# A change to a kernel

A Trainium2 kernel in Tile for eight cores. Each change is traced through the code before it is run; then its result is given, and at the end why.

## The inputs

From the reference program:

~~~python
D_MODEL = 1024
BATCH = 1
SEQ = 2048
DEPTH = 1
N_META = 16
MIX_WIDTH = 2 * D_MODEL
DN_HEAD_DIM = 128
DN_WIDTH = D_MODEL
DN_HEADS = DN_WIDTH // DN_HEAD_DIM
DN_CONV = 4
CHUNK = 64
SC_WIDTH = MIX_WIDTH - DN_WIDTH
SC_CONV = 3
EPS = 1e-6
SPLITS = (
    3 * DN_WIDTH,
    4 * DN_WIDTH,
    4 * DN_WIDTH + DN_HEADS,
    4 * DN_WIDTH + 2 * DN_HEADS,
    4 * DN_WIDTH + 2 * DN_HEADS + SC_WIDTH,
    4 * DN_WIDTH + 2 * DN_HEADS + 2 * SC_WIDTH,
    4 * DN_WIDTH + 2 * DN_HEADS + 3 * SC_WIDTH,
)
IN_COLS = 4 * DN_WIDTH + 2 * DN_HEADS + 4 * SC_WIDTH
kernel_name = "hymba_gdn_shortconv_hybrid"
_drawn_inputs = setup_float32
def setup_float32(seed: int = 0) -> dict:
    key = jax.random.key(0)
    ks = jax.random.split(key, 12)
    x = jax.random.normal(ks[0], (BATCH, SEQ, D_MODEL), jnp.float32)
    meta_tokens = jax.random.normal(ks[1], (N_META, D_MODEL), jnp.float32)
    norm_g = 1.0 + 0.02 * jax.random.normal(ks[2], (DEPTH, D_MODEL), jnp.float32)
    w_in = jax.random.normal(ks[3], (DEPTH, D_MODEL, IN_COLS), jnp.float32) * (D_MODEL ** -0.5)
    dn_conv_w = jax.random.normal(ks[4], (DEPTH, DN_CONV, 3 * DN_WIDTH), jnp.float32) * (DN_CONV ** -0.5)
    dn_A_log = jnp.log(jax.random.uniform(ks[5], (DEPTH, DN_HEADS), jnp.float32, 1.0, 16.0))
    dt = jnp.exp(jax.random.uniform(ks[6], (DEPTH, DN_HEADS), jnp.float32, np.log(1e-3), np.log(1e-1)))
    dn_dt_bias = dt + jnp.log(-jnp.expm1(-dt))
    dn_out_g = 1.0 + 0.02 * jax.random.normal(ks[7], (DEPTH, DN_HEAD_DIM), jnp.float32)
    sc_conv_w = jax.random.normal(ks[8], (DEPTH, SC_CONV, SC_WIDTH), jnp.float32) * (SC_CONV ** -0.5)
    w_out = jax.random.normal(ks[9], (DEPTH, MIX_WIDTH, D_MODEL), jnp.float32) * (MIX_WIDTH ** -0.5)
    final_g = 1.0 + 0.02 * jax.random.normal(ks[10], (D_MODEL,), jnp.float32)
    return {"x": x, "meta_tokens": meta_tokens, "norm_g": norm_g, "w_in": w_in,
            "dn_conv_w": dn_conv_w, "dn_A_log": dn_A_log, "dn_dt_bias": dn_dt_bias,
            "dn_out_g": dn_out_g, "sc_conv_w": sc_conv_w, "w_out": w_out, "final_g": final_g}
def setup_float32(seed=0):
    import zlib
    import numpy as np
    out = dict(_drawn_inputs(seed))
    spreads = {}
    factors = {'meta_tokens': 3.271, 'norm_g': 2.956, 'dn_out_g': 7.781, 'final_g': 2.921}
    for name, (base, spread) in spreads.items():
        noise = np.random.default_rng([zlib.crc32(name.encode()), seed]).standard_normal(out[name].shape)
        drawn = base * np.exp(spread * noise) if base else spread * noise
        out[name] = __import__('jax').numpy.asarray(drawn.astype(out[name].dtype))
    for name, factor in factors.items():
        out[name] = (out[name] * factor).astype(out[name].dtype)
    return out
def setup_inputs():
    return {k: jnp.asarray(v).astype(jnp.bfloat16) for k, v in setup_float32(0).items()}
~~~

## The kernel

This version passes the check below. Parts that the changes do not touch are left out, as marked.

~~~python
import numpy as np
import ml_dtypes
import concourse.bass as bass
from concourse import mybir
BF = mybir.dt.bfloat16
F32 = mybir.dt.float32
ALU = mybir.AluOpType
ACTF = mybir.ActivationFunctionType
GROUP = [list(range(8))]
D = 1024
NM = 16
NT = 17
POS = NT * 128
EPS = 1e-6
LEVELS = (2, 4, 8, 16, 32, 64)
NEG = -1e30
def input_shard_spec():
    return {}
def _consts():
    i = np.arange(128)
    ident = np.eye(128, dtype=np.float32)
    cum = (i[:, None] <= i[None, :]).astype(np.float32)
# ... lines 23 to 31 left out
class Sched:
    def __init__(self):
        self.t = 0.0
        self.eng = {"A": 0.0, "D": 0.0, "P": 0.0, "X": 0.0}
        self.ev = {}
        self.chains = []
    def add(self, prio, gen):
        self.chains.append([prio, 0.0, None, gen])
    def run(self):
        while self.chains:
# ... lines 42 to 56 left out
            except StopIteration:
                self.chains = [d for d in self.chains if d is not c]
                continue
            if r[0] == "wait":
                c[2] = r[1]
            elif r[0] == "sig":
# ... lines 63 to 69 left out
            else:
# ... lines 71 to 78 left out
                c[1] = now + 0.1 if r[1] else self.t
                for e, d in (r[2] if len(r) > 2 else ()):
                    self.eng[e] = max(self.eng[e], self.t) + d
def kernel(tc, ins, outs):
    nc = tc.nc
    out = outs[0]
    V, S, P, T = nc.vector, nc.scalar, nc.gpsimd, nc.tensor
    x, w_in, w_out = ins["x"], ins["w_in"], ins["w_out"]
    pid = nc.partition_id()
    cbf, cf32 = _consts()
    cbf_d = nc.inline_tensor(cbf, name="cbf")
    cf32_d = nc.inline_tensor(cf32, name="cf32")
    def after(inst, dep):
        tc.add_manual_dep(inst.ins, dep.ins.name,
                          mybir.DependencyInfo(mybir.DependencyClass.Sync, mybir.DependencyReason.DATA), reason="order")
    with (
        tc.sbuf_pool(name="big", bufs=1) as big,
        tc.sbuf_pool(name="work", bufs=2) as work,
        tc.psum_pool(name="ps", bufs=1) as ps,
    ):
        xo = big.tile([128, 2, D], BF, name="xo")
        nc.sync.dma_start(out=xo[:, 0, :], in_=x[0, bass.ds(pid * 128, 128), :])
        C = big.tile([128, cbf.shape[1]], BF, name="C")
        nc.scalar.dma_start(out=C[:, 0:512], in_=cbf_d[:, 0:512])
        pr = big.tile([24, 128], BF, name="pr")
        nc.scalar.dma_start(out=pr[0:8, :], in_=ins["norm_g"][0].rearrange("(k p) -> k p", p=128))
        nc.sync.dma_start(out=xo[:, 1, :], in_=x[0, bass.ds(pid * 128 + 1024, 128), :])
        ident = C[:, 0:128]
        strict = C[:, 128:256]
        incl = C[:, 256:384]
        m1t = C[:, 384:512]
        levm = {b: C[:, 512 + 128 * n:640 + 128 * n] for n, b in enumerate(LEVELS[:-1])}
        xm = big.tile([NM, D], BF, name="xm", tag="mixc1")
        nc.scalar.dma_start(out=xm[:], in_=ins["meta_tokens"][:, :])
        wv = w_in[0].rearrange("(k p) c -> p k c", p=128)
        wqkv = big.tile([128, 3, 8, 128], BF, name="wqkv", tag="wqkv")
        for s in (2, 1, 0):
            nc.sync.dma_start(out=wqkv[:, s], in_=wv[:, :, bass.ds(pid * 128 + s * 1024, 128)])
        cw = ins["dn_conv_w"]
        for j in range(4):
            nc.sync.dma_start(
                out=pr[8 + 3 * j:11 + 3 * j, :],
                in_=cw[0, j].rearrange("(s c) -> s c", s=3)[:, bass.ds(pid * 128, 128)],
            )
        nc.sync.dma_start(out=pr[20:23, :], in_=ins["sc_conv_w"][0, :, bass.ds(pid * 128, 128)])
        nc.sync.dma_start(out=pr[23:24, :], in_=ins["dn_out_g"][:, :])
        hd = big.tile([128, 2], BF, name="hd")
        nc.sync.dma_start(out=hd[:, 0:1], in_=ins["dn_A_log"][0:1, bass.ds(pid, 1)].to_broadcast([128, 1]))
        nc.sync.dma_start(out=hd[:, 1:2], in_=ins["dn_dt_bias"][0:1, bass.ds(pid, 1)].to_broadcast([128, 1]))
        onesf = big.tile([128, 128], F32, name="onesf")
        ones1 = big.tile([128, 1], BF, name="ones1")
        V.memset(ones1[:], 1.0)
        mhalf = big.tile([128, 4], F32, name="mhalf")
        V.memset(mhalf[:], -0.5)
        eb = big.tile([128, 1], F32, name="eb")
        V.memset(eb[:], EPS)
        hm = big.tile([128, 8, 128], BF, name="hm", tag="hm")
        V.memset(hm[:], 0.0)
        V.memset(onesf[:], 1.0)
        hmine = [big.tile([128, 8, 128], BF, name=f"hmine{i}", tag=f"hmine{i}") for i in range(2)]
        hx = [big.tile([128, 8, 8, 128], BF, name=f"hx{i}", tag=f"hx{i}") for i in range(2)]
        def rsq(a):
            p, n = a.shape
            P.tensor_scalar(a, a, EPS, None, ALU.add)
            P.tensor_tensor(a, a, mhalf[0:p, 0:n], ALU.pow)
        def stats(src, n):
            ss = work.tile([128, 1], F32, name="ss", bufs=3)
            xs = work.tile([128, D], BF, name="xs", tag="xs", bufs=3)
            S.activation(xs[:n], src, ACTF.Square, scale=1.0 / 32, accum_out=ss[:n])
            rsq(ss[:n])
            return xs, ss
        def scaled(src, n, st):
            xs, ss = st
            V.tensor_scalar(xs[:n], src, ss[:n], None, ALU.mult)
            return xs
        ms = tc.manual_schedule(engines={mybir.EngineType.PE, mybir.EngineType.DVE, mybir.EngineType.Pool})
        ms.__enter__()
        BT = ("mm", "mm", "dA", "dA", "dB", "dB")
        bank_n = [0]
        def bank(shape, name):
            tag = BT[bank_n[0] % 6]
            bank_n[0] += 1
            return ps.tile(shape, F32, name=name, tag=tag, bufs=2)
        def transp(xs, n, k0, k1):
            pt = bank([128, 4, 128], "pt")
            for k in range(k0, k1):
                T.matmul(pt[:, k - k0, 0:n], lhsT=xs[:n, k * 128:(k + 1) * 128],
                         rhs=ident[0:n, 0:n], start=True, stop=True)
            return pt
        st0 = stats(xo[:, 0, :], 128)
        st1 = stats(xo[:, 1, :], 128)
        xs0 = scaled(xo[:, 0, :], 128, st0)
        pp = ps.tile([128, 24], F32, name="pp", tag="s", bufs=1)
        T.matmul(pp[:, 0:8], lhsT=pr[0:8, :], rhs=ident[0:8, 0:8], start=True, stop=True)
        gT = big.tile([128, 8], F32, name="gT")
        V.tensor_copy(gT[:], pp[:, 0:8])
        PIECES = ((0, 0, 2), (0, 2, 5), (0, 5, 8), (1, 0, 4), (1, 4, 8))
        bc = []
        xss = {0: xs0}
        with tc.collective(replica_groups=GROUP, shared_outs=[hx[0][:], hx[1][:]], sems=len(PIECES)) as cc:
            for n, (i, k0, k1) in enumerate(PIECES):
                if i not in xss:
                    xss[i] = scaled(xo[:, i, :], 128, st1)
                pt = transp(xss[i], 128, k0, k1)
                V.tensor_tensor(hmine[i][:, k0:k1, :], pt[:, 0:k1 - k0, :],
                                gT[:, k0:k1].unsqueeze(2).to_broadcast([128, k1 - k0, 128]), ALU.mult)
                cc.remote_dma_broadcast_einops(
                    hx[i][:, :, k0:k1, :].rearrange("p r k t -> p r (k t)"),
                    hmine[i][:, k0:k1, :].rearrange("p k t -> p (k t)"),
                    remote_sem=cc.sems[n], repeat="R p c -> S p R c")
                bc.append(cc.last_trigger)
            for n, (i, k0, k1) in enumerate(PIECES):
                cc.wait_inc(cc.sems[n], 16, acquire=[hx[i][:, :, k0:k1, :]])
        prT = big.tile([128, 24], F32, name="prT")
        dog = prT[:, 23:24]
        hdf = big.tile([128, 2], F32, name="hdf")
        na = big.tile([128, 1], F32, name="na")
        def meta():
            pp = ps.tile([128, 24], F32, name="pp2", tag="s", bufs=1)
            T.matmul(pp[:], lhsT=pr[:], rhs=ident[0:24, 0:24], start=True, stop=True)
            V.tensor_copy(prT[:, 8:20], pp[:, 8:20])
            V.tensor_scalar(prT[:, 20:23], pp[:, 20:23], 0.5, None, ALU.mult)
            V.tensor_copy(prT[:, 23:24], pp[:, 23:24])
            V.tensor_copy(hdf[:], hd[:])
            S.activation(na[:], hdf[:, 0:1], ACTF.Exp)
            V.tensor_scalar(na[:], na[:], -1.0, None, ALU.mult)
            xs = scaled(xm[:], NM, stats(xm[:], NM))
            pt = ps.tile([128, 8, NM], F32, name="ptm", tag="s", bufs=1)
            for k in range(8):
                T.matmul(pt[:, k, :], lhsT=xs[:NM, k * 128:(k + 1) * 128], rhs=ident[0:NM, 0:NM], start=True, stop=True)
            V.tensor_tensor(hm[:, :, 112:128], pt[:], gT[:].unsqueeze(2).to_broadcast([128, 8, NM]), ALU.mult)
        def late(o, i_, n=2):
            after(nc.sync.dma_start(out=o, in_=i_), bc[n])
        wab = big.tile([128, 8, 16], BF, name="wab")
        late(wab[:], wv[:, :, 4096:4112], 1)
        wab1 = big.tile([128, 8, 2], BF, name="wab1")
        late(wab1[:, :, 0:1], wv[:, :, bass.ds(pid + 4096, 1)])
        late(wab1[:, :, 1:2], wv[:, :, bass.ds(pid + 4104, 1)])
        cum = big.tile([128, 128], F32, name="cum")
        late(cum[:], cf32_d[:, :])
        wz = big.tile([128, 8, 128], BF, name="wz")
        late(wz[:], wv[:, :, bass.ds(pid * 128 + 3072, 128)], 4)
        wsc = big.tile([128, 4, 8, 128], BF, name="wsc")
        for s in (1, 2, 0, 3):
            late(wsc[:, s], wv[:, :, bass.ds(pid * 128 + 4112 + s * 1024, 128)], 4)
        late(C[:, 512:], cbf_d[:, 512:], 4)
        wo = big.tile([128, 16, D], BF, name="wo")
        wov = w_out[0].rearrange("(k p) c -> p k c", p=128)
        for n in (2, 3, 0, 1):
            late(wo[:, 4 * n:4 * n + 4, :], wov[:, 4 * n:4 * n + 4, :], 4)
        fg = big.tile([128, D], BF, name="fg")
        late(fg[:], ins["final_g"][:].unsqueeze(0).to_broadcast([128, D]), 4)
        qk = big.tile([128, 2, POS], BF, name="qk")
        vT = big.tile([128, POS], BF, name="vT")
        P.memset(qk[:, :, 0:112], 0.0)
        P.memset(vT[:, 0:112], 0.0)
        pre = [big.tile([128, 3 + NM + 2048], BF, name=f"pre{s}", tag=f"pre{s}") for s in range(3)]
        for s in range(3):
            P.memset(pre[s][:, 0:3], 0.0)
        abm = big.tile([128, 8, 2, 2], F32, name="abm")
        sp = big.tile([128, 2, NT], F32, name="sp")
        abr = big.tile([128, 8, 2, 2], F32, name="abr")
        abz = big.tile([128, 2], F32, name="abz")
        def exchange(dst, src):
            with tc.collective(replica_groups=GROUP, shared_outs=[dst], sems=1) as cc:
                cc.remote_dma_broadcast_einops(dst, src, remote_sem=cc.sems[0], rearrange="R p S c -> S p R c")
                cc.wait_inc(cc.sems[0], 16, acquire=[dst])
        def gates_ab():
            pab = ps.tile([128, 3, 16], F32, name="pab", tag="s", bufs=1)
            for i in range(2):
                for k in range(8):
                    T.matmul(pab[:, i, :], lhsT=hmine[i][:, k, :], rhs=wab[:, k, :], start=(k == 0), stop=(k == 7))
            for k in range(8):
                T.matmul(pab[:, 2, 0:2], lhsT=hm[:, k, :], rhs=wab1[:, k, :], start=(k == 0), stop=(k == 7))
            V.tensor_copy(abm[:].rearrange("p s i h -> p i h s"), pab[:, 0:2, :].rearrange("p i (h s) -> p i h s", h=2))
            V.tensor_copy(abz[:], pab[:, 2, 0:2])
            exchange(abr[:].rearrange("p r i h -> p r (i h)"), abm[:].rearrange("p s i h -> p s (i h)"))
        G = big.tile([128, 2, NT], F32, name="G")
        g = big.tile([128, NT], F32, name="g")
        def gates_g():
            for h, sc, bi in ((0, 1.0, hdf[:, 1:2]), (1, -1.0, 0.0)):
                S.activation(sp[:, h, 0:1], abz[:, h:h + 1], ACTF.Softplus, scale=sc, bias=bi)
                S.activation(sp[:, h, 1:17].rearrange("p (i r) -> p r i", i=2), abr[:, :, :, h], ACTF.Softplus, scale=sc, bias=bi)
            V.tensor_scalar(g[:], sp[:, 0, :], na[:], None, ALU.mult)
        def gates_cum():
            pg = ps.tile([128, 2, NT], F32, name="pg", tag="s", bufs=1)
            T.matmul(pg[:, 0, :], lhsT=cum[:], rhs=g[:], start=True, stop=True)
            T.matmul(pg[:, 1, :], lhsT=onesf[:], rhs=g[:], start=True, stop=True)
            V.tensor_copy(G[:], pg[:])
        pss = ps.tile([128, 2, NT], F32, name="pss", tag="o", bufs=1)
        zs = big.tile([128, 2048], BF, name="zs")
        def rhs_of(wi, k):
            w = wi - 1
            return hx[w // 2][:, 4 * (w % 2):4 * (w % 2) + 4, k, :]
        def gproj(w, wi, dst_ps):
            for k in range(8):
                rhs = hm[:, k, 112:128] if wi == 0 else rhs_of(wi, k)
                T.matmul(dst_ps, lhsT=w[:, k, :], rhs=rhs, start=(k == 0), stop=(k == 7))
                if wi:
                    yield (0.263, ())
            if wi == 0:
                yield (0.2, ())
        def drain(gen):
            for _ in gen:
                pass
        def span(wi):
            return (0, NM) if wi == 0 else (NM + 512 * (wi - 1), 512)
        taps = lambda s: [prT[:, 8 + 3 * j + s:9 + 3 * j + s] for j in range(4)]
        lag = []
        def conv(wi, s, pm):
            t0, n = span(wi)
            S.copy(pre[s][:, 3 + t0:3 + t0 + n], pm[:, 0:n])
            cv = work.tile([128, 512], BF, name="cv", tag="cv", bufs=5)
            tp = taps(s)
            S.activation(cv[:, 0:n], pm[:, 0:n], ACTF.Copy, scale=tp[3])
            if wi:
                c0 = work.tile([128, 512], BF, name="c0", tag="cv", bufs=5)
                P.tensor_tensor(c0[:, 0:n], pre[s][:, t0:t0 + n], tp[0].to_broadcast([128, n]), ALU.mult)
            def tap(j):
                V.scalar_tensor_tensor(cv[:, 0:n], pre[s][:, t0 + j:t0 + j + n], tp[j], cv[:, 0:n], ALU.mult, ALU.add)
            def fin():
                if wi:
                    V.tensor_tensor(cv[:, 0:n], cv[:, 0:n], c0[:, 0:n], ALU.add)
                else:
                    tap(0)
                dst = (qk[:, s, :] if s < 2 else vT[:])[:, 112 + t0:112 + t0 + n]
                S.activation(dst, cv[:, 0:n], ACTF.Silu)
                if s == 0:
                    pend.append(squares(wi))
            lag.append([lambda: tap(2), lambda: tap(1), fin])
            step_conv()
        def step_conv():
            for one in list(lag):
                one.pop(0)()
                if not one:
                    lag.remove(one)
        def squares(wi):
            t0, n = span(wi)
            lo, hi = (0, 128) if wi == 0 else (112 + t0, 112 + t0 + n)
            sqk = work.tile([128, 2, 512], BF, name="sqk", tag="xs", bufs=3)
            V.tensor_tensor(sqk[:, :, 0:hi - lo], qk[:, :, lo:hi], qk[:, :, lo:hi], ALU.mult)
            return sqk, lo, hi
        def ssq(args):
            sqk, lo, hi = args
            for c in range(lo // 128, hi // 128):
                for s in range(2):
                    T.matmul(pss[:, s, c:c + 1], lhsT=sqk[:, s, c * 128 - lo:(c + 1) * 128 - lo], rhs=ones1[:],
                             start=True, stop=True)
        def z_window(wi):
            pz = bank([128, 512], "pz")
            drain(gproj(wz, wi, pz[:]))
            S.activation(zs[:, 512 * (wi - 1):512 * wi], pz[:], ACTF.Silu)
        pend = []
        pms = {}
        for n, (i, k0, k1) in enumerate(PIECES[:3]):
            if n == 2:
                meta()
                pm0 = ps.tile([128, 3, 16], F32, name="pm0", tag="s", bufs=1)
                for s in (2, 1, 0):
                    drain(gproj(wqkv[:, s], 0, pm0[:, s, :]))
# ... lines 339 to 341 left out
                        pms[wi, s] = bank([128, 512], "pm")
                    for k in range(k0, k1):
                        T.matmul(pms[wi, s][:], lhsT=wqkv[:, s, k, :], rhs=rhs_of(wi, k), start=(k == 0), stop=(k == 7))
        for s in (2, 1, 0):
            conv(0, s, pm0[:, s, :])
        for wi in (1, 2):
            for s in (2, 1, 0):
                conv(wi, s, pms[wi, s])
        gates_ab()
        for wi in (3, 4):
            for s in (2, 1, 0):
                pm = bank([128, 512], "pm")
                drain(gproj(wqkv[:, s], wi, pm[:]))
                conv(wi, s, pm)
            if wi == 3:
                gates_g()
            else:
                step_conv()
                step_conv()
            z_window(2 * wi - 5)
            if wi == 3:
                for _ in range(2):
                    ssq(pend.pop(0))
                gates_cum()
            else:
                ssq(pend.pop(0))
                ssq(pend.pop(0))
            z_window(2 * wi - 4)
        mixc = [big.tile([128, 8, 128], BF, name=f"mixc{i}", tag=f"mixc{i}") for i in range(2)]
        mixall = big.tile([128, 3, 8, 128], BF, name="mixall", tag="wqkv")
        mixd = [mixall[:, 0], mixall[:, 1]]
        mixcr = [big.tile([128, 8, 128], BF, name=f"mixcr{i}", tag=f"hmine{i}") for i in range(2)]
        mixdr = [big.tile([128, 8, 128], BF, name="mixdr0", tag="hm")[:], mixall[:, 2]]
        fin = [big.tile([128, 8, D], BF, name=f"fin{i}", tag=f"hx{i}") for i in range(2)]
        hf = [big.tile([128, D], F32, name=f"hf{i}", tag=f"pre{i + 1}") for i in range(2)]
        ch = big.tile([128, 2 + NM + 2048], BF, name="ch", tag="pre0")
        def fbank(name):
            return ps.tile([128, 512], F32, name=name, tag="mm", bufs=2)
        def mixc_at(wi):
            w = wi - 1
            return mixc[w // 2][:, 4 * (w % 2):4 * (w % 2) + 4, :].rearrange("p s t -> p (s t)")
        def sc_chain():
            P.memset(ch[:, 0:2], 0.0)
            for wi in range(5):
                t0, n = span(wi)
                pc = fbank("pc")
                yield from gproj(wsc[:, 1], wi, pc[:, 0:n])
                scc = work.tile([128, 512], BF, name="scc", tag="cv", bufs=5)
                S.copy(scc[:, 0:n], pc[:, 0:n])
                ph = fbank("ph")
                yield from gproj(wsc[:, 2], wi, ph[:, 0:n])
                V.tensor_tensor(ch[:, 2 + t0:2 + t0 + n], ph[:, 0:n], scc[:, 0:n], ALU.mult)
                if wi == 0:
                    continue
                y = work.tile([128, 512], BF, name="y", tag="cv", bufs=5)
# ... lines 397 to 404 left out
            for wi in range(1, 5):
                pz = fbank("pzz")
                yield from gproj(wsc[:, 3], wi, pz[:])
                th = work.tile([128, 512], BF, name="th", bufs=1)
# ... lines 409 to 423 left out
        def out_half(mr, s, q):
            pw = fbank("pw")
            for r in range(8):
                T.matmul(pw[:], lhsT=mr[:, r, :], rhs=wo[:, s * 8 + r, q * 512:(q + 1) * 512],
                         start=(r == 0), stop=(r == 7))
                yield (0.263, ())
            return pw
        def out_chain():
            for i in range(2):
                yield ("wait", f"osc{i}")
                yield ("wait", f"mixd{i}")
                yield (0, [("X", 3.0)])
                h = hf[i]
# ... lines 437 to 440 left out
                ss = work.tile([128, 1], F32, name="ss", bufs=3)
                of = work.tile([128, D], BF, name="of", tag="xs", bufs=3)
# ... lines 443 to 447 left out
                with tc.collective(replica_groups=GROUP, shared_outs=[fin[i][:]], sems=1) as cc:
                    cc.remote_dma_broadcast_einops(fin[i][:], of[:], remote_sem=cc.sems[0], repeat="R p c -> S p R c")
                    cc.wait_inc(cc.sems[0], 16, acquire=[fin[i][:]])
                nc.sync.dma_start(out=out[0, i * 1024:(i + 1) * 1024, :].rearrange("(r p) c -> p r c", p=128), in_=fin[i][:])
                yield (0, (), [("D", 1.2)])
        gd = {}
        def gates_chain():
            def sm(name, shape=(128, NT)):
                gd[name] = big.tile(list(shape), F32, name=name)
                return gd[name]
            lnr = sm("lnr", (128, 2, NT))
            yield (0, [("X", 2.5)])
            while pend:
                ssq(pend.pop(0))
            S.activation(lnr[:], pss[:], ACTF.Ln, bias=eb[:])
            Gc, Gt = G[:, 0, :], G[:, 1, :]
            e = sm("e", (128, 2, NT))
            ehl = gd["ehl"] = big.tile([128, 2, 2, NT], BF, name="ehl")
            b1 = sm("b1")
            gb = sm("gb")
            V.tensor_tensor(gb[:], Gc, sp[:, 1, :], ALU.subtract)
            V.scalar_tensor_tensor(e[:, 1, :], lnr[:, 1, :], -0.5, gb[:], ALU.mult, ALU.add)
            V.scalar_tensor_tensor(b1[:], lnr[:, 1, :], -0.5, Gc, ALU.mult, ALU.subtract)
            V.scalar_tensor_tensor(e[:, 0, :], lnr[:, 0, :], -0.5, Gc, ALU.mult, ALU.add)
            V.tensor_scalar(e[:, 0, :], e[:, 0, :], -0.5 * float(np.log(128.0)), None, ALU.add)
            V.tensor_copy(ehl[:, 0], e[:])
            V.tensor_tensor(ehl[:, 1], e[:], ehl[:, 0], ALU.subtract)
            yield (0.2, [("A", 1.6), ("D", 0.9)])
            yield ("sig", "gates")
            tmp = sm("tmp")
            V.tensor_tensor(tmp[:], Gt, b1[:], ALU.add)
            s2 = sm("s2")
            S.activation(s2[:], e[:, 1, :], ACTF.Exp)
            V.tensor_scalar(s2[:], s2[:], -1.0, None, ALU.mult)
            skd = sm("skd")
            S.activation(skd[:], tmp[:], ACTF.Exp)
            beta = sm("beta")
            S.activation(beta[:], sp[:, 1, :], ACTF.Exp, scale=-1.0)
            gl = sm("gl")
            S.activation(gl[:], Gt, ACTF.Exp)
            yield (0, (), [("A", 0.4)])
        yfull = {}
        for b in LEVELS:
            for par in range(2):
                yt = big.tile([128, 4, 128], BF, name=f"yf{b}_{par}")
                P.memset(yt[:], 0.0)
                yfull[b, par] = yt
        Sf = big.tile([128, 128], F32, name="Sf")
        V.memset(Sf[:], 0.0)
        class Grp:
            def __init__(self, gi, cs):
                self.gi, self.cs, self.n = gi, cs, len(cs)
                self.np = 0
            def t(self, name):
                return name if self.n > 1 else name + "_0"
            @property
            def b(self):
                return 2 if self.n > 1 else 1
            @property
            def b3(self):
                return 3 if self.n > 1 else 1
            @property
            def b4(self):
                return 4 if self.n > 1 else 1
            def ps(self, shape, name):
                if self.n > 1:
                    return ps.tile(shape, F32, name=name, tag="dA" if self.gi % 2 else "dB", bufs=2)
                self.np += 1
                return ps.tile(shape, F32, name=name, tag="so"[self.np % 2], bufs=1)
        def chain(G_):
            cs, n, dp = G_.cs, G_.n, G_.ps
            p0, p1, W = cs[0] * 128, (cs[-1] + 1) * 128, n * 128
            f = n / 4
            yield ("wait", "gates")
            ehl, b1, skd, s2, beta = gd["ehl"], gd["b1"], gd["skd"], gd["s2"], gd["beta"]
            pe1 = dp([128, 4, 128], "pe1")
# ... lines 524 to 529 left out
            D1 = work.tile([128, n, 128], BF, name="D1", tag=G_.t("D1"), bufs=G_.b)
# ... lines 531 to 538 left out
            F = work.tile([128, W], BF, name="F", tag=G_.t("F"), bufs=G_.b3)
# ... lines 540 to 543 left out
            nT = work.tile([128, n, 128], BF, name="nT", tag=G_.t("nT"), bufs=G_.b)
            kq = work.tile([128, n, 2, 128], BF, name="kq", tag=G_.t("kq"), bufs=G_.b4)
            T.matmul(pe2[:, 0:n, :], lhsT=ident, rhs=incl.unsqueeze(1).to_broadcast([128, n, 128]), start=False, stop=True,
                     skip_group_check=True)
            D2 = work.tile([128, n, 128], BF, name="D2", tag=G_.t("D2"), bufs=G_.b)
# ... lines 549 to 562 left out
            def mask(b, eng):
                nTb[b] = work.tile([128, n, 128], BF, name="nTb", tag=G_.t("nTb"), bufs=6 if n > 1 else 3)
                eng.tensor_tensor(nTb[b][:], nT[:], levm[b].unsqueeze(1).to_broadcast([128, n, 128]), ALU.mult)
            XX = work.tile([128, 2, n, 128], BF, name="XX", tag=G_.t("XX"), bufs=G_.b)
# ... lines 567 to 575 left out
            vn = work.tile([128, n, 2, 128], BF, name="vn", tag=G_.t("vn"), bufs=G_.b)
            for h in range(0, n, 2):
# ... lines 578 to 587 left out
                yield (0.26, (), [("A", 0.5), ("D", 0.7)])
            yield ("wait", f"init{G_.gi}")
            px = dp([128, 4, 128], "px")
            for m in range(n):
# ... lines 592 to 595 left out
            for b in LEVELS:
# ... lines 597 to 599 left out
                Y = yfull[b, G_.gi % 2]
# ... lines 601 to 607 left out
                else:
                    yield ("wait", f"m{G_.gi}_{b}")
                    for m in range(n):
                        T.matmul(py[:, m, :], lhsT=nTb[b][:, m, :], rhs=vX[:, 0, m, :, 0, :], start=True, stop=True)
# ... lines 612 to 619 left out
                if b == 64:
                    V.tensor_tensor(vX[:, 1, 0:n, 0, 1, :], pz[:, 1, 0:n, :], vX[:, 1, 0:n, 0, 1, :], ALU.add)
                    yield (0.14 * f, [("D", 0.34)])
                    break
                for m in range(n):
                    T.matmul(pz[:, 0, m, :], lhsT=XX[:, 1, m, :], rhs=vY[:, m, :, 0, :], start=True, stop=True)
                a = XX[:]
                both = bass.AP(a.tensor, a.offset, [a.ap[0], [n * 128 + b, 2], [2 * b, n * nb], [1, b]])
                src = pz[:, :, 0:n, :].rearrange("p s c (m b) -> p s (c m) b", b=b)
                V.tensor_tensor(both, src, both, ALU.add)
                yield (0.28 * f, [("D", 0.6)])
            uw = work.tile([128, n, 2, 128], BF, name="uw", tag=G_.t("uw"), bufs=G_.b3)
            at = work.tile([128, n, 128], BF, name="at", tag=G_.t("at"), bufs=G_.b3)
            qe = work.tile([128, n, 128], BF, name="qe", tag=G_.t("qe"), bufs=G_.b3)
            for h in range(0, n, 2):
                m2 = min(2, n - h)
                pu = dp([128, 2, 256], "pu")
                for m in range(h, h + m2):
                    T.matmul(pu[:, m - h, :], lhsT=XX[:, 1, m, :], rhs=vn[:, m, :, :], start=True, stop=True)
                S.copy(uw[:, h:h + m2, :, :], pu[:, 0:m2, :].rearrange("p c (s d) -> p c s d", s=2))
                yield (0.26, [("A", 0.48)] if h or n == 1 else (), [] if h else [("A", 0.48)])
            for h in range(0, n, 2):
                m2 = min(2, n - h)
                pa = dp([128, 2, 256], "pa")
                for m in range(h, h + m2):
                    T.matmul(pa[:, m - h, :], lhsT=uw[:, m, 1, :], rhs=kq[:, m, :, :], start=True, stop=True)
                S.copy(at[:, h:h + m2, :], pa[:, 0:m2, 0:128])
                V.tensor_tensor(qe[:, h:h + m2, :], pa[:, 0:m2, 128:256],
                                qd[:, h * 128:(h + m2) * 128].rearrange("p (c d) -> p c d", d=128), ALU.add)
                yield (0.26, [("A", 0.34)], [("D", 0.34)])
            G_.kq, G_.uw, G_.at, G_.qe = kq, uw, at, qe
            yield ("sig", f"uw{G_.gi}")
        Sbs = {}
        def scan_chain(groups):
            pS4 = None
            for G_ in groups:
                yield ("wait", f"uw{G_.gi}")
                gl = gd["gl"]
                if pS4 is None:
                    pS4 = ps.tile([128, 4, 128], F32, name="pS4", tag="s", bufs=1)
                for m, c in enumerate(G_.cs):
                    if c < NT - 1:
                        pS = pS4[:, c % 4, :]
                        T.matmul(pS, lhsT=G_.kq[:, m, 0, :], rhs=G_.uw[:, m, 0, :], start=True, stop=(c == 0))
                        if c > 0:
                            T.matmul(pS, lhsT=G_.at[:, m, :], rhs=Sbs[c][:], start=False, stop=True)
                        Sb = work.tile([128, 128], BF, name="Sb", bufs=8)
                        V.scalar_tensor_tensor(Sb[:], Sf[:], gl[:, c:c + 1], pS, ALU.mult, ALU.add)
                        V.scalar_tensor_tensor(Sf[:], Sf[:], gl[:, c:c + 1], pS, ALU.mult, ALU.add)
                        Sbs[c + 1] = Sb
                        yield (0.13, [("D", 0.27)], [("D", 0.27)])
                    if c % 2 == 1:
                        yield ("sig", f"S{c}")
        def o_chain(groups):
            for G_ in groups:
                if G_.gi == 0:
                    continue
                for m0 in (0, 2):
                    c0 = G_.cs[m0]
                    yield ("wait", f"S{c0}")
                    po = ps.tile([128, 2, 128], F32, name="po", tag="o", bufs=1)
                    for j in range(2):
                        m = m0 + j
                        T.matmul(po[:, j, :], lhsT=G_.kq[:, m, 1, :], rhs=G_.uw[:, m, 0, :], start=True, stop=False)
                        T.matmul(po[:, j, :], lhsT=G_.qe[:, m, :], rhs=Sbs[c0 + j][:], start=False, stop=True)
                    so = work.tile([128, 2], F32, name="so")
                    og = work.tile([128, 2, 128], BF, name="og", bufs=3)
                    for j in range(2):
                        S.activation(og[:, j, :], po[:, j, :], ACTF.Square, scale=float(128 ** -0.5), accum_out=so[:, j:j + 1])
                    yield (0.26, [("A", 0.5)])
                    rsq(so[:])
                    yield (0, [("P", 0.8)])
                    og = work.tile([128, 2, 128], BF, name="og", bufs=3)
                    for j in range(2):
                        S.activation(og[:, j, :], po[:, j, :], ACTF.Copy, scale=so[:, j:j + 1])
                    yield (0, [("A", 0.32)])
                    pot = ps.tile([128, 2, 128], F32, name="pot", tag="o", bufs=1)
                    for j in range(2):
                        T.matmul(pot[:, j, :], lhsT=og[:, j, :], rhs=ident, start=True, stop=True)
                    i, s0 = (c0 - 1) // 8, (c0 - 1) % 8
                    V.scalar_tensor_tensor(mixd[i][:, s0:s0 + 2, :], pot[:], dog,
                                           zs[:, (c0 - 1) * 128:(c0 + 1) * 128].rearrange("p (c t) -> p c t", t=128),
                                           ALU.mult, ALU.mult)
                    yield (0.13, [("D", 0.35)])
                    if s0 == 6:
                        exchange(mixdr[i], mixd[i])
                        yield ("sig", f"mixd{i}")
        g0 = Grp(0, [0])
        gs = [Grp(1 + i, list(range(1 + 4 * i, 5 + 4 * i))) for i in range(4)]
        def chain2(a, b):
            yield from chain(a)
            yield from chain(b)
        sched = Sched()
        sched.add(0, gates_chain())
        sched.add(1, scan_chain([g0] + gs))
        sched.add(2, o_chain([g0] + gs))
        sched.add(3, chain2(gs[0], gs[2]))
        sched.add(4, chain2(gs[1], gs[3]))
        sched.add(3.5, chain(g0))
        sched.add(5, out_chain())
        sched.add(6, sc_chain())
        sched.run()
        ms.__exit__(None, None, None)
~~~

## The check

Each version is built for the chip and then run in the instruction-level simulator with its race detector on. The run must end, and the outputs must be finite and agree with the reference within bounds. A version can fail by a data race, a semaphore race, a deadlock, NaN or inf, wrong values, a read of memory that it has not written, or a refusal by the build. The simulator fills memory that was never written with NaN and refuses most reads of bytes that still belong to an earlier tile. Tile gives a tile its slot at its first write; tiles of one tag take their slots in the order in which the code first writes them, while other ready work may be reordered; a deadlock over slots is found when the kernel is built. The race detector takes semaphore waits and drains, with what follows from them, as order. Queue order serves between TensorE's matmuls and transposes, except in the row-tile case below; on another engine it does not order a compute instruction's write after an earlier compute instruction's read, whatever the distance. It also counts as data races, when nothing orders them, two engines on one PSUM bank and 32-partition quadrant, reads included; two matmuls from different row tiles of one tiling mode into one bank and quadrant; and two Pool instructions in which different Q7 cores both read or both write the same 16 partitions, the cores being counted from each operand's start partition. A wait on an engine's compute instruction covers its earlier compute instructions. Most reads of SBUF or PSUM bytes last written under another tensor's name are refused, padding included.

## Change 1, to the kernel above

~~~diff
--- before.py
+++ after.py
@@ -112,7 +112,10 @@
         nc.scalar.dma_start(out=xm[:], in_=ins["meta_tokens"][:, :])
         wv = w_in[0].rearrange("(k p) c -> p k c", p=128)
         wqkv = big.tile([128, 3, 8, 128], BF, name="wqkv", tag="wqkv")
+        wab = big.tile([128, 8, 16], BF, name="wab")
         for s in (2, 1, 0):
+            if s == 0:
+                nc.sync.dma_start(out=wab[:], in_=wv[:, :, 4096:4112])
             nc.sync.dma_start(out=wqkv[:, s], in_=wv[:, :, bass.ds(pid * 128 + s * 1024, 128)])
         cw = ins["dn_conv_w"]
         for j in range(4):
@@ -123,8 +126,8 @@
         nc.sync.dma_start(out=pr[20:23, :], in_=ins["sc_conv_w"][0, :, bass.ds(pid * 128, 128)])
         nc.sync.dma_start(out=pr[23:24, :], in_=ins["dn_out_g"][:, :])
         hd = big.tile([128, 2], BF, name="hd")
-        nc.sync.dma_start(out=hd[:, 0:1], in_=ins["dn_A_log"][0:1, bass.ds(pid, 1)].to_broadcast([128, 1]))
-        nc.sync.dma_start(out=hd[:, 1:2], in_=ins["dn_dt_bias"][0:1, bass.ds(pid, 1)].to_broadcast([128, 1]))
+        nc.scalar.dma_start(out=hd[:, 0:1], in_=ins["dn_A_log"][0:1, bass.ds(pid, 1)].to_broadcast([128, 1]))
+        nc.scalar.dma_start(out=hd[:, 1:2], in_=ins["dn_dt_bias"][0:1, bass.ds(pid, 1)].to_broadcast([128, 1]))
         onesf = big.tile([128, 128], F32, name="onesf")
         ones1 = big.tile([128, 1], BF, name="ones1")
         V.memset(ones1[:], 1.0)
@@ -151,7 +154,7 @@
             xs, ss = st
             V.tensor_scalar(xs[:n], src, ss[:n], None, ALU.mult)
             return xs
-        ms = tc.manual_schedule(engines={mybir.EngineType.PE, mybir.EngineType.DVE, mybir.EngineType.Pool})
+        ms = tc.manual_schedule(engines={mybir.EngineType.PE, mybir.EngineType.DVE, mybir.EngineType.Pool, mybir.EngineType.Activation})
         ms.__enter__()
         BT = ("mm", "mm", "dA", "dA", "dB", "dB")
         bank_n = [0]
@@ -165,14 +168,27 @@
                 T.matmul(pt[:, k - k0, 0:n], lhsT=xs[:n, k * 128:(k + 1) * 128],
                          rhs=ident[0:n, 0:n], start=True, stop=True)
             return pt
+        hdf = big.tile([128, 2], F32, name="hdf")
+        na = big.tile([128, 1], F32, name="na")
         st0 = stats(xo[:, 0, :], 128)
         st1 = stats(xo[:, 1, :], 128)
+        stm = stats(xm[:], NM)
+        V.tensor_copy(hdf[:], hd[:])
+        S.activation(na[:], hdf[:, 0:1], ACTF.Exp)
+        V.tensor_scalar(na[:], na[:], -1.0, None, ALU.mult)
         xs0 = scaled(xo[:, 0, :], 128, st0)
         pp = ps.tile([128, 24], F32, name="pp", tag="s", bufs=1)
         T.matmul(pp[:, 0:8], lhsT=pr[0:8, :], rhs=ident[0:8, 0:8], start=True, stop=True)
         gT = big.tile([128, 8], F32, name="gT")
         V.tensor_copy(gT[:], pp[:, 0:8])
         PIECES = ((0, 0, 2), (0, 2, 5), (0, 5, 8), (1, 0, 4), (1, 4, 8))
+        abm = big.tile([128, 8, 3, 2], F32, name="abm")
+        abr = big.tile([128, 8, 3, 2], F32, name="abr")
+        sp = big.tile([128, 2, NT], F32, name="sp")
+        def exchange(dst, src):
+            with tc.collective(replica_groups=GROUP, shared_outs=[dst], sems=1) as cc:
+                cc.remote_dma_broadcast_einops(dst, src, remote_sem=cc.sems[0], rearrange="R p S c -> S p R c")
+                cc.wait_inc(cc.sems[0], 16, acquire=[dst])
         bc = []
         xss = {0: xs0}
         with tc.collective(replica_groups=GROUP, shared_outs=[hx[0][:], hx[1][:]], sems=len(PIECES)) as cc:
@@ -191,29 +207,25 @@
                 cc.wait_inc(cc.sems[n], 16, acquire=[hx[i][:, :, k0:k1, :]])
         prT = big.tile([128, 24], F32, name="prT")
         dog = prT[:, 23:24]
-        hdf = big.tile([128, 2], F32, name="hdf")
-        na = big.tile([128, 1], F32, name="na")
-        def meta():
+        xs = scaled(xm[:], NM, stm)
+        pt = ps.tile([128, 8, NM], F32, name="ptm", tag="s", bufs=1)
+        for k in range(8):
+            T.matmul(pt[:, k, :], lhsT=xs[:NM, k * 128:(k + 1) * 128], rhs=ident[0:NM, 0:NM], start=True, stop=True)
+        V.tensor_tensor(hm[:, :, 112:128], pt[:], gT[:].unsqueeze(2).to_broadcast([128, 8, NM]), ALU.mult)
+        pab = ps.tile([128, 3, 16], F32, name="pab", tag="o", bufs=1)
+        for i in range(3):
+            for k in range(8):
+                T.matmul(pab[:, i, :], lhsT=hmine[i][:, k, :] if i < 2 else hm[:, k, :], rhs=wab[:, k, :], start=(k == 0), stop=(k == 7))
+        V.tensor_copy(abm[:].rearrange("p s i h -> p i h s"), pab[:].rearrange("p i (h s) -> p i h s", h=2))
+        exchange(abr[:].rearrange("p r i h -> p r (i h)"), abm[:].rearrange("p s i h -> p s (i h)"))
+        def params():
             pp = ps.tile([128, 24], F32, name="pp2", tag="s", bufs=1)
             T.matmul(pp[:], lhsT=pr[:], rhs=ident[0:24, 0:24], start=True, stop=True)
             V.tensor_copy(prT[:, 8:20], pp[:, 8:20])
             V.tensor_scalar(prT[:, 20:23], pp[:, 20:23], 0.5, None, ALU.mult)
             V.tensor_copy(prT[:, 23:24], pp[:, 23:24])
-            V.tensor_copy(hdf[:], hd[:])
-            S.activation(na[:], hdf[:, 0:1], ACTF.Exp)
-            V.tensor_scalar(na[:], na[:], -1.0, None, ALU.mult)
-            xs = scaled(xm[:], NM, stats(xm[:], NM))
-            pt = ps.tile([128, 8, NM], F32, name="ptm", tag="s", bufs=1)
-            for k in range(8):
-                T.matmul(pt[:, k, :], lhsT=xs[:NM, k * 128:(k + 1) * 128], rhs=ident[0:NM, 0:NM], start=True, stop=True)
-            V.tensor_tensor(hm[:, :, 112:128], pt[:], gT[:].unsqueeze(2).to_broadcast([128, 8, NM]), ALU.mult)
         def late(o, i_, n=2):
             after(nc.sync.dma_start(out=o, in_=i_), bc[n])
-        wab = big.tile([128, 8, 16], BF, name="wab")
-        late(wab[:], wv[:, :, 4096:4112], 1)
-        wab1 = big.tile([128, 8, 2], BF, name="wab1")
-        late(wab1[:, :, 0:1], wv[:, :, bass.ds(pid + 4096, 1)])
-        late(wab1[:, :, 1:2], wv[:, :, bass.ds(pid + 4104, 1)])
         cum = big.tile([128, 128], F32, name="cum")
         late(cum[:], cf32_d[:, :])
         wz = big.tile([128, 8, 128], BF, name="wz")
@@ -235,30 +247,12 @@
         pre = [big.tile([128, 3 + NM + 2048], BF, name=f"pre{s}", tag=f"pre{s}") for s in range(3)]
         for s in range(3):
             P.memset(pre[s][:, 0:3], 0.0)
-        abm = big.tile([128, 8, 2, 2], F32, name="abm")
-        sp = big.tile([128, 2, NT], F32, name="sp")
-        abr = big.tile([128, 8, 2, 2], F32, name="abr")
-        abz = big.tile([128, 2], F32, name="abz")
-        def exchange(dst, src):
-            with tc.collective(replica_groups=GROUP, shared_outs=[dst], sems=1) as cc:
-                cc.remote_dma_broadcast_einops(dst, src, remote_sem=cc.sems[0], rearrange="R p S c -> S p R c")
-                cc.wait_inc(cc.sems[0], 16, acquire=[dst])
-        def gates_ab():
-            pab = ps.tile([128, 3, 16], F32, name="pab", tag="s", bufs=1)
-            for i in range(2):
-                for k in range(8):
-                    T.matmul(pab[:, i, :], lhsT=hmine[i][:, k, :], rhs=wab[:, k, :], start=(k == 0), stop=(k == 7))
-            for k in range(8):
-                T.matmul(pab[:, 2, 0:2], lhsT=hm[:, k, :], rhs=wab1[:, k, :], start=(k == 0), stop=(k == 7))
-            V.tensor_copy(abm[:].rearrange("p s i h -> p i h s"), pab[:, 0:2, :].rearrange("p i (h s) -> p i h s", h=2))
-            V.tensor_copy(abz[:], pab[:, 2, 0:2])
-            exchange(abr[:].rearrange("p r i h -> p r (i h)"), abm[:].rearrange("p s i h -> p s (i h)"))
         G = big.tile([128, 2, NT], F32, name="G")
         g = big.tile([128, NT], F32, name="g")
         def gates_g():
             for h, sc, bi in ((0, 1.0, hdf[:, 1:2]), (1, -1.0, 0.0)):
-                S.activation(sp[:, h, 0:1], abz[:, h:h + 1], ACTF.Softplus, scale=sc, bias=bi)
-                S.activation(sp[:, h, 1:17].rearrange("p (i r) -> p r i", i=2), abr[:, :, :, h], ACTF.Softplus, scale=sc, bias=bi)
+                S.activation(sp[:, h, 0:1], abr[:, 0, 2, h:h + 1], ACTF.Softplus, scale=sc, bias=bi)
+                S.activation(sp[:, h, 1:17].rearrange("p (i r) -> p r i", i=2), abr[:, :, 0:2, h], ACTF.Softplus, scale=sc, bias=bi)
             V.tensor_scalar(g[:], sp[:, 0, :], na[:], None, ALU.mult)
         def gates_cum():
             pg = ps.tile([128, 2, NT], F32, name="pg", tag="s", bufs=1)
@@ -332,7 +326,7 @@
         pms = {}
         for n, (i, k0, k1) in enumerate(PIECES[:3]):
             if n == 2:
-                meta()
+                params()
                 pm0 = ps.tile([128, 3, 16], F32, name="pm0", tag="s", bufs=1)
                 for s in (2, 1, 0):
                     drain(gproj(wqkv[:, s], 0, pm0[:, s, :]))
@@ -342,20 +336,18 @@
                         pms[wi, s] = bank([128, 512], "pm")
                     for k in range(k0, k1):
                         T.matmul(pms[wi, s][:], lhsT=wqkv[:, s, k, :], rhs=rhs_of(wi, k), start=(k == 0), stop=(k == 7))
+        gates_g()
         for s in (2, 1, 0):
             conv(0, s, pm0[:, s, :])
         for wi in (1, 2):
             for s in (2, 1, 0):
                 conv(wi, s, pms[wi, s])
-        gates_ab()
         for wi in (3, 4):
             for s in (2, 1, 0):
                 pm = bank([128, 512], "pm")
                 drain(gproj(wqkv[:, s], wi, pm[:]))
                 conv(wi, s, pm)
-            if wi == 3:
-                gates_g()
-            else:
+            if wi == 4:
                 step_conv()
                 step_conv()
             z_window(2 * wi - 5)
@@ -651,15 +643,12 @@
             yield ("sig", f"uw{G_.gi}")
         Sbs = {}
         def scan_chain(groups):
-            pS4 = None
             for G_ in groups:
                 yield ("wait", f"uw{G_.gi}")
                 gl = gd["gl"]
-                if pS4 is None:
-                    pS4 = ps.tile([128, 4, 128], F32, name="pS4", tag="s", bufs=1)
                 for m, c in enumerate(G_.cs):
                     if c < NT - 1:
-                        pS = pS4[:, c % 4, :]
+                        pS = ps.tile([128, 128], F32, name="pS", tag="so"[c % 2] if c > 8 else "s", bufs=1)[:]
                         T.matmul(pS, lhsT=G_.kq[:, m, 0, :], rhs=G_.uw[:, m, 0, :], start=True, stop=(c == 0))
                         if c > 0:
                             T.matmul(pS, lhsT=G_.at[:, m, :], rhs=Sbs[c][:], start=False, stop=True)
@@ -668,42 +657,38 @@
                         V.scalar_tensor_tensor(Sf[:], Sf[:], gl[:, c:c + 1], pS, ALU.mult, ALU.add)
                         Sbs[c + 1] = Sb
                         yield (0.13, [("D", 0.27)], [("D", 0.27)])
-                    if c % 2 == 1:
-                        yield ("sig", f"S{c}")
-        def o_chain(groups):
-            for G_ in groups:
-                if G_.gi == 0:
-                    continue
-                for m0 in (0, 2):
-                    c0 = G_.cs[m0]
-                    yield ("wait", f"S{c0}")
-                    po = ps.tile([128, 2, 128], F32, name="po", tag="o", bufs=1)
-                    for j in range(2):
-                        m = m0 + j
-                        T.matmul(po[:, j, :], lhsT=G_.kq[:, m, 1, :], rhs=G_.uw[:, m, 0, :], start=True, stop=False)
-                        T.matmul(po[:, j, :], lhsT=G_.qe[:, m, :], rhs=Sbs[c0 + j][:], start=False, stop=True)
-                    so = work.tile([128, 2], F32, name="so")
-                    og = work.tile([128, 2, 128], BF, name="og", bufs=3)
-                    for j in range(2):
-                        S.activation(og[:, j, :], po[:, j, :], ACTF.Square, scale=float(128 ** -0.5), accum_out=so[:, j:j + 1])
-                    yield (0.26, [("A", 0.5)])
-                    rsq(so[:])
-                    yield (0, [("P", 0.8)])
-                    og = work.tile([128, 2, 128], BF, name="og", bufs=3)
-                    for j in range(2):
-                        S.activation(og[:, j, :], po[:, j, :], ACTF.Copy, scale=so[:, j:j + 1])
-                    yield (0, [("A", 0.32)])
-                    pot = ps.tile([128, 2, 128], F32, name="pot", tag="o", bufs=1)
-                    for j in range(2):
-                        T.matmul(pot[:, j, :], lhsT=og[:, j, :], rhs=ident, start=True, stop=True)
-                    i, s0 = (c0 - 1) // 8, (c0 - 1) % 8
-                    V.scalar_tensor_tensor(mixd[i][:, s0:s0 + 2, :], pot[:], dog,
-                                           zs[:, (c0 - 1) * 128:(c0 + 1) * 128].rearrange("p (c t) -> p c t", t=128),
-                                           ALU.mult, ALU.mult)
-                    yield (0.13, [("D", 0.35)])
-                    if s0 == 6:
-                        exchange(mixdr[i], mixd[i])
-                        yield ("sig", f"mixd{i}")
+                    yield ("sig", f"S{c}")
+        def o_unit(G_, m0, w, tag, bufs):
+            c0 = G_.cs[m0]
+            yield ("wait", f"S{c0 + w - 2}")
+            po = ps.tile([128, 4, 128], F32, name="po", tag=tag, bufs=bufs)
+            for j in range(w):
+                m = m0 + j
+                T.matmul(po[:, j, :], lhsT=G_.kq[:, m, 1, :], rhs=G_.uw[:, m, 0, :], start=True, stop=False)
+                T.matmul(po[:, j, :], lhsT=G_.qe[:, m, :], rhs=Sbs[c0 + j][:], start=False, stop=True)
+            so = work.tile([128, 2], F32, name="so", bufs=4)
+            og = work.tile([128, 2, 128], BF, name="og", bufs=3)
+            for j in range(w):
+                S.activation(og[:, j, :], po[:, j, :], ACTF.Square, scale=float(128 ** -0.5), accum_out=so[:, j:j + 1])
+            yield (0.13 * w, [("A", 0.25 * w)])
+            rsq(so[:, 0:w])
+            yield (0, [("P", 0.8)])
+            for j in range(w):
+                S.activation(og[:, j, :], po[:, j, :], ACTF.Copy, scale=so[:, j:j + 1])
+            yield (0, [("A", 0.25 * w)])
+            for j in range(w):
+                T.matmul(po[:, 2 + j, :], lhsT=og[:, j, :], rhs=ident, start=True, stop=True)
+            i, s0 = (c0 - 1) // 8, (c0 - 1) % 8
+            V.scalar_tensor_tensor(mixd[i][:, s0:s0 + w, :], po[:, 2:2 + w, :], dog,
+                                   zs[:, (c0 - 1) * 128:(c0 - 1 + w) * 128].rearrange("p (c t) -> p c t", t=128),
+                                   ALU.mult, ALU.mult)
+            yield (0.07 * w, [("D", 0.2 * w)])
+            if s0 + w == 8:
+                exchange(mixdr[i], mixd[i])
+                yield ("sig", f"mixd{i}")
+        def seq(*chains):
+            for one in chains:
+                yield from one
         g0 = Grp(0, [0])
         gs = [Grp(1 + i, list(range(1 + 4 * i, 5 + 4 * i))) for i in range(4)]
         def chain2(a, b):
@@ -712,7 +697,9 @@
         sched = Sched()
         sched.add(0, gates_chain())
         sched.add(1, scan_chain([g0] + gs))
-        sched.add(2, o_chain([g0] + gs))
+        sched.add(2, seq(*(o_unit(o, m0, 2, "o", 1) for o in gs[0:2] for m0 in (0, 2))))
+        for m0, w, gi, tag in ((0, 2, 2, "dA"), (2, 2, 2, "dA"), (0, 2, 3, "dB"), (2, 1, 3, "dB"), (3, 1, 3, "mm")):
+            sched.add(2.1, o_unit(gs[gi], m0, w, tag, 2))
         sched.add(3, chain2(gs[0], gs[2]))
         sched.add(4, chain2(gs[1], gs[3]))
         sched.add(3.5, chain(g0))
~~~

### Trace

1. The diff in order.
 - `wab` is loaded on the sync queue before `wqkv[:, 0]`; the `hd` loads move to the scalar queue.
 - Activation joins the manual schedule.
 - `stm`, `hdf` and `na` move ahead of the broadcast.
 - `abm` and `abr` grow to [128,8,3,2]; `sp` and `exchange` move up.
 - `meta` splits: the `ptm`, `hm`, `pab` and exchange work becomes inline, the rest is `params()`. `pab` moves from tag `s` to tag `o`. `wab1` and `abz` vanish.
 - `gates_g` runs before the convolutions.
 - `pS4` becomes one `pS` per chunk: tag `s` up to c=8, then alternating `o` and `s`.
 - `o_chain` becomes `o_unit`s on `o`, `dA`, `dB` and `mm`, with one `po` of four 128-column parts, one `og` and four `so` slots.

2. Loads. Does anything read `wab` or `hd` before a write? `in_=wv[:, :, 4096:4112]` fills all 16 columns, and both columns of `hd` are written before `V.tensor_copy(hdf[:], hd[:])`. Both DMAs are written before any reader, so Tile makes readers wait for their completion.

3. Early statistics. Tag `xs` has three slots and three tiles are first written by Activation: st0, st1, stm. `ss` also has three. `scaled` rewrites the same tile, so no fourth is needed before the PE has read them. The first `sqk` comes after the `ptm` matmuls, so its slot comes free by earlier-written instructions.

4. Meta gates. Is row 2 of `pab` the former `abz`? `hm` has zeros at 0..111 and meta at 112..127, and `lhsT=hm[:, k, :]` with the 16-column `wab` gives every head on every core. `pab` holds 3×16 values, all written. The copy views are both [128,3,2,8]. The exchange sends 6 elements per head to core S and puts core R's in slot R. Every core's `hm` is equal, so `abr[:, 0, 2, h]` is the old `abz` for this core's head. `abr[:, :, 0:2, h]` keeps the old shape [128,8,2]. The values agree.

5. Tag `o`, one slot. `pab` is first written by the PE, and read by `V.tensor_copy(abm...)`, before `pss` is first written in `ssq`. `pss` is read by the `Ln` in `gates_chain` before `sig gates`, and g0 waits for that signal. g0 alternates `o` and `s`. Tag `s` runs pp, ptm, pp2, pm0, pg, g0, pS; each reader is written before the next first write. `pm0` is read in `conv(0, ...)` before `pg`.

6. Activation in written order. Written order respects every data dependence, so only a slot wait can close a cycle: a first write whose slot is freed by an instruction written later on a queue that the writer blocks. Tag `cv` has 5 slots. At conv n+2, tiles of n and n+1 take four, the new `cv` the fifth, and `c0` is a sixth. That `c0` is written by Pool and waits for the Vector add of n, the last reader of the older `c0`. At n+3 the Activation write of `cv` finds a slot freed by the Silu of n already written ahead of it. `gates_g` waits for `abr`, whose send precedes it on all engines. No cycle is found here.

7. `sqk`: squares of windows 0, 1, 2 fill the three `xs` slots; two `ssq` pops follow in the wi=3 trip; then windows 3 and 4 enter and `pend` is again three long. The limit holds.

8. Scan indices. c=0 writes `Sbs[1]`; c=8 is on `s`; c=9 on `o`; c=15 on `o` writes `Sbs[16]`. Units: c0=1, w=2 waits S1, so `Sbs[1]` and `Sbs[2]` exist. c0=7 waits S7. c0=15, w=1 waits S14; c0=16, w=1 waits S15. Every `Sbs` index exists. `Sb` has 8 slots: c=15 needs `Sbs[8]` read by the c0=7 unit, and c=10 needs `Sbs[3]` read by the c0=3 unit.

9. Can c=9 take `o` while the c0=7 unit still owes its second matmuls? That would block the PE ahead of its own release. The unit spans about 0.26+0.5+0.8+0.5 µs by its estimates, and the four `o` units run in sequence, about 9 µs. c=9 waits for `uw3`, and group 3 starts only after group 1's whole chain, six levels included, so it likely trails the `o` units. `run` is partly left out; it is likely, not proved.

10. `po` in one bank: 4×128×4 bytes = 2048. The second set's matmul into part 2 could write while Activation's second copy reads part 1 of the same bank. This is one tile, so Tile's same-bank tracking orders the pair; the Trainium skill's page "PSUM — Partial Sum Buffer" says that two engines' access to one bank and quadrant at once is a collision. `start=True` on part 2 clears bits over the bank, but parts 0 and 1 are complete; each accumulating pair is adjacent. The values survive.

11. `og` reused: Square writes it as scratch, Copy rewrites it, the PE reads it, all under one name. For slots, c16 needs the `og` of c0=11. A cycle on Activation's own queue needs c11's Copy to be written after c16's Square. Scan steps cost about 0.54 µs, so S15 is some 2.2 µs past S11, while c11's Copy comes near 1.8 µs. If only c11's PE read is later, Activation waits for the PE, which is harmless unless PE work ahead of that read needs Activation work written after the Square. A narrow margin, but it closes by the estimates. The fourth `so` slot leaves more room.

12. Does the last exchange precede other `mixd[1]` writes? Only c0=16 meets `s0 + w == 8` there. Its list place is last, it starts after c15 with equal step costs, and c13 starts two scan steps earlier. Pool serves their `rsq` in the same order, so the other writes are expected to be written first.

13. Tags `dA` and `dB`: units of group 3 use `dA` after `uw3`, when no chain remains on it; units of group 4 use `dB` after `uw4`. Two units, two slots each.

14. Tag `mm`, two slots: `sc_chain` may hold one half-accumulated tile and `out_chain` another when the c16 unit first writes its `po`. The PE would then wait for tiles whose last matmuls stand later in its own order. It needs `sc_chain` unfinished and `out_half` in progress at S15. `sc_chain` is partly left out and so is `run`; the printed lines do not show that coincidence, nor exclude it.

15. Forecast: values, names, shapes and bank order hold. The riskiest new access is c16's `po` on `mm`, followed by c=9's `pS` on `o`, closed only by `yield ("wait", f"uw{G_.gi}")`. If the version fails, a slot deadlock at build comes first. The expectation is a pass.

Verdict before the run: it passes the check (chance of passing: 69 in 100).

### Result

The version passed the check.

## Why change 1 passed

A near version deadlocked:

~~~text
concourse.bass_interp.DeadlockException: Deadlock detected!
Tile po_2066 (needed by I-2067, InstMatmult from kernel.py::667) is waiting for a slot of tag 'dB' of pool 'ps' (bufs=2); all of that tag's slots are held by po_2034, po_2056.
If the tiles on a line above must be live at the same time, raise bufs= for their tag or give some of them another tag.
Core 0, ins I-2068, InstMatmult from kernel.py::668 deadlocked waiting for instruction I-2067, InstMatmult from kernel.py::667 to start in instruction I-2068
Core 0, ins I-2071, InstActivation from kernel.py::672 deadlocked waiting for instruction I-2068, InstMatmult from kernel.py::668 to complete in instruction I-2071
[cut]
~~~

From that version to this one:

~~~diff
--- before.py
+++ after.py
@@ -699,6 +699,6 @@
         sched.add(1, scan_chain([g0] + gs))
         sched.add(2, seq(*(o_unit(o, m0, 2, "o", 1) for o in gs[0:2] for m0 in (0, 2))))
-        for m0, w, gi in ((0, 2, 2), (2, 2, 2), (0, 2, 3), (2, 1, 3), (3, 1, 3)):
-            sched.add(2.1, o_unit(gs[gi], m0, w, "dA" if gi == 2 else "dB", 2))
+        for m0, w, gi, tag in ((0, 2, 2, "dA"), (2, 2, 2, "dA"), (0, 2, 3, "dB"), (2, 1, 3, "dB"), (3, 1, 3, "mm")):
+            sched.add(2.1, o_unit(gs[gi], m0, w, tag, 2))
         sched.add(3, chain2(gs[0], gs[2]))
         sched.add(4, chain2(gs[1], gs[3]))
~~~

The place that could most easily break is the last output unit's slot. In the near version all three units of `gs[3]` took `"dA" if gi == 2 else "dB"`, so three `po` tiles shared tag `dB` with `bufs=2`.

The message shows the third, `po_2066`, waiting while `po_2034` and `po_2056` hold both slots. Its matmul blocks the in-order PE queue. A holder is freed only after its second set of matmuls, `T.matmul(po[:, 2 + j, :], lhsT=og[:, j, :], rhs=ident, ...)`, and the `V.scalar_tensor_tensor` that reads their result. The rule, from Tile's slot handling and the message, is that under a manual schedule that lists PE a slot wait on PE must not stand ahead of the PE work that frees the slot. Likely at least one holder's second matmuls stood behind `po_2066`; the printed part of the message does not name them.

The passing version gives `(3, 1, 3, "mm")` to that unit, so `dB` sees two units for two slots. On `mm`, `sc_chain` and `out_half` use tiles through `fbank`, with `bufs=2`. The build passed, so this emitted order holds no such cycle. The order itself comes from `Sched.run`, partly left out.

The near version stopped at build, so nothing of it reached a chip.

The trace in hindsight. The forecast was right. Steps 13 and 14 decided it: two units for two `dB` slots, and the c16 unit on `mm`. Step 14 named the right mechanism, PE waiting on a slot freed later in its own order, but left it open; the pass settles it for this emitted order.

Step 9's "about 9 µs" is a rough estimate, not a false step: its own "0.26+0.5+0.8+0.5" is 2.06, so four units make about 8.2, 8.8 with each unit's final 0.14 for the PE, and 10.4 with its 0.4 for the Vector engine as well. Its conclusion on `o` is settled by the pass.

Steps 9, 11, 12 and 14 rested on cost estimates or on the left-out `run`; step 6 on a partial queue count. Step 1 is wrong in one detail: the `pab` and exchange work that becomes inline came from `gates_ab`, not from `meta`.

To carry over. When output units are moved onto shared PSUM tags under a manual schedule, count per tag the units that can be open together against `bufs`, and check that no PE first write waits for a slot that later PE work frees.
